# A change to a kernel

A Trainium2 kernel in raw Bass. Each change is traced through the code before it is run; then its result is given, and at the end why.

## The inputs

From the reference program:

~~~python
D_MODEL = 2048
BATCH = 1
SEQ = 256
DEPTH = 1
GRID_W = 64
MIX_WIDTH = D_MODEL
NA_WIDTH = D_MODEL // 4
NA_HEAD_DIM = 64
NA_HEADS = NA_WIDTH // NA_HEAD_DIM
NA_WIN_ROWS = 8
NA_WIN_COLS = 16
RW_WIDTH = 3 * D_MODEL // 8
RW_HEAD_DIM = 64
RW_HEADS = RW_WIDTH // RW_HEAD_DIM
DECAY_LORA = 64
ICLR_LORA = 64
GATE_LORA = 128
RET_WIDTH = MIX_WIDTH - NA_WIDTH - RW_WIDTH
RET_HEAD_DIM = 128
RET_HEADS = RET_WIDTH // RET_HEAD_DIM
RET_CHUNK = 128
NA_IN_COLS = 3 * NA_WIDTH
RW_IN_COLS = 3 * RW_WIDTH + 2 * DECAY_LORA + 2 * ICLR_LORA + GATE_LORA
RET_IN_COLS = 4 * RET_WIDTH
IN_COLS = NA_IN_COLS + RW_IN_COLS + RET_IN_COLS
D_FF = 4 * D_MODEL
NORM_EPS = 1e-6
LNX_EPS = 64e-5
kernel_name = 'hybrid_natten_rwkv7_retention_encoder'
_drawn_inputs = setup_inputs
def setup_inputs(seed: int = 0) -> dict:
    key = jax.random.key(seed)
    ks = jax.random.split(key, 24)
    f32 = jnp.float32
    def nrm(k, shape, scale):
        return jax.random.normal(k, shape, f32) * scale
    def gain(k, shape, base=1.0):
        return base + 0.05 * jax.random.normal(k, shape, f32)
    return {
        'x': nrm(ks[0], (BATCH, SEQ, D_MODEL), 1.0),
        'pre_mix_g': gain(ks[1], (DEPTH, D_MODEL)),
        'w_in': nrm(ks[2], (DEPTH, D_MODEL, IN_COLS), D_MODEL ** -0.5),
        'na_rpb': nrm(ks[3], (DEPTH, NA_HEADS, 2 * NA_WIN_ROWS - 1, 2 * NA_WIN_COLS - 1), 0.5),
        'rw_mu_prev': jax.random.uniform(ks[4], (DEPTH, RW_IN_COLS), f32, 0.0, 0.5),
        'rw_mu_next': jax.random.uniform(ks[5], (DEPTH, RW_IN_COLS), f32, 0.0, 0.5),
        'rw_w0': jax.random.uniform(ks[6], (DEPTH, 2, RW_WIDTH), f32, -4.0, 1.0),
        'rw_w2': nrm(ks[7], (DEPTH, 2, DECAY_LORA, RW_WIDTH), 0.5 * DECAY_LORA ** -0.5),
        'rw_a0': nrm(ks[8], (DEPTH, 2, RW_WIDTH), 0.5),
        'rw_a2': nrm(ks[9], (DEPTH, 2, ICLR_LORA, RW_WIDTH), 0.5 * ICLR_LORA ** -0.5),
        'rw_k_k': gain(ks[10], (DEPTH, RW_WIDTH), 0.85),
        'rw_k_a': gain(ks[11], (DEPTH, RW_WIDTH), 1.0),
        'rw_r_k': nrm(ks[12], (DEPTH, RW_HEADS, RW_HEAD_DIM), 0.1),
        'rw_g2': nrm(ks[13], (DEPTH, GATE_LORA, RW_WIDTH), GATE_LORA ** -0.5),
        'rw_lnx_g': gain(ks[14], (DEPTH, RW_WIDTH)),
        'rw_lnx_b': nrm(ks[15], (DEPTH, RW_WIDTH), 0.02),
        'w_out': nrm(ks[16], (DEPTH, MIX_WIDTH, D_MODEL), MIX_WIDTH ** -0.5),
        'post_mix_g': gain(ks[17], (DEPTH, D_MODEL)),
        'pre_mlp_g': gain(ks[18], (DEPTH, D_MODEL)),
        'w_up': nrm(ks[19], (DEPTH, D_MODEL, D_FF), D_MODEL ** -0.5),
        'w_down': nrm(ks[20], (DEPTH, D_FF, D_MODEL), D_FF ** -0.5),
        'post_mlp_g': gain(ks[21], (DEPTH, D_MODEL)),
    }
def setup_inputs(seed=0):
    import zlib
    import numpy as np
    out = dict(_drawn_inputs(seed))
    spreads = {}
    factors = {'rw_w2': 2.84, 'rw_k_k': 4.04, 'rw_lnx_b': 5.356}
    for name, (base, spread) in spreads.items():
        noise = np.random.default_rng([zlib.crc32(name.encode()), seed]).standard_normal(out[name].shape)
        drawn = base * np.exp(spread * noise) if base else spread * noise
        out[name] = __import__('jax').numpy.asarray(drawn.astype(out[name].dtype))
    for name, factor in factors.items():
        out[name] = (out[name] * factor).astype(out[name].dtype)
    return out
~~~

## The kernel

This version passes the check below. Parts that the changes do not touch are left out, as marked.

~~~python
from contextlib import ExitStack
import math
import numpy as np
import concourse.bass as bass
from concourse import mybir
ALU = mybir.AluOpType
ACT = mybir.ActivationFunctionType
F32 = mybir.dt.float32
F32R = mybir.dt.float32r
AX_X = mybir.AxisListType.X
P = 128
T = 256
TT = T // P
D = 2048
KT = D // P
NA_W, RW_W, RET_W = D // 4, 3 * D // 8, 3 * D // 8
NA_HEADS, NA_HD = NA_W // 64, 64
GRID_W, ROWS, WIN = 64, T // 64, 16
NA_T, RW_CT, RET_CT = 3 * NA_W // P, RW_W // P, RET_W // P
# ... lines 20 to 25 left out
C = 64
NC = T // C
LEVELS = [2, 4, 8, 16, 32]
# ... lines 29 to 31 left out
HALF_KT = KT // 2
RAW = 4
# ... lines 34 to 45 left out
GROUP_OF = {ct: n // 2 for n, ct in enumerate(RW_ORDER)}
def group_tiles(g):
    if g < RW_GROUPS:
        return list(range(2 * g, min(2 * g + 2, RW_T)))
    return [RW_T + 2 * (g - RW_GROUPS), RW_T + 2 * (g - RW_GROUPS) + 1]
def group_of_tile(n):
    return n // 2 if n < RW_T else RW_GROUPS + (n - RW_T) // 2
def column_of_tile(n):
    if n < RW_T:
        return NA_T + RW_ORDER[n]
# ... lines 56 to 62 stand in the diff
MIX_DEPTHS = 19 * KT // 2
def depths_before():
    def spread(first, depths, gaps):
        return [first + depths * n // gaps for n in range(gaps)]
    tail = DEPTHS - MIX_DEPTHS - LAST_DEPTHS - TAIL_DEPTHS
    dense = DENSE_STEP * DENSE_GAPS
    done = spread(0, dense, DENSE_GAPS)
    done += spread(dense, tail - dense, RW_CT * TURN_GAPS)
    done += spread(tail, TAIL_DEPTHS, TAIL_GAPS)
# ... lines 72 to 81 left out
for _n, _w in (("g1", KT), ("g2", KT), ("mup", RW_T), ("mun", RW_T), ("w0", 2 * RW_CT), ("a0", 2 * RW_CT),
# ... lines 83 to 92 left out
CST, CST_N = offsets(("ident", P), ("ones", P), ("bm", 4 * P), ("off", (len(LEVELS) + 1) * C), ("eye", C), ("keep", T))
LATE, LATE_N = offsets(("flip", P), ("win", GRID_W), ("turn", P), ("cos", T), ("sin", T))
def constants():
    c = np.zeros((P, CST_N), np.float32)
    late = np.zeros((P, LATE_N), np.float32)
    def put(name, a):
        dst, (lo, hi) = (c, CST[name]) if name in CST else (late, LATE[name])
        dst[:, lo:hi] = a.reshape(P, -1)
# ... lines 101 to 121 left out
    off = np.stack([(j // (2 * m) == t // (2 * m)) & (j // m != t // m) for m in [1] + LEVELS], 1)
# ... lines 123 to 140 left out
def layer(nc, x, pre_mix_g, w_in, na_rpb, rw_mu_prev, rw_mu_next, rw_w0, rw_w2, rw_a0, rw_a2, rw_k_k, rw_k_a,
          rw_r_k, rw_g2, rw_lnx_g, rw_lnx_b, w_out, post_mix_g, pre_mlp_g, w_up, w_down, post_mlp_g,
          cst_d, late_d, decay_d, out):
    with ExitStack() as ctx:
# ... lines 145 to 149 left out
        w_hi = sb("w_hi", [P, SPLIT, HALF], F32R)
        w_lo = sb("w_lo", [P, SPLIT, HALF], F32R)
        act_hi = sb("act_hi", [P, KT, T], F32R)
        act_lo = sb("act_lo", [P, KT, T], F32R)
        u_hi, u_lo = act_hi[:, 0:U_RING], act_lo[:, 0:U_RING]
        cst = sb("cst", [P, CST_N])
        vec = sb("vec", [P, VEC_N])
        small = sb("small", [P, 256])
        ARENA = 32896
# ... lines 159 to 164 stand in the diff
        def const(name):
            return cst[:, CST[name][0]:CST[name][1]]
        def vect(name):
            return vec[:, VEC[name][0]:VEC[name][1]]
        ident, ones = const("ident"), const("ones")
        bm_mask = const("bm").rearrange("p (d e t) -> p d e t", d=2, e=2)
        off = const("off").rearrange("p (m t) -> p m t", t=C)
        eye = const("eye")
        keep = const("keep")
# ... lines 174 to 188 left out
        sig_w = cut(X1, 2, T)
        rate = cut(X1 + 512, 2, T)
        kkn = cut(X1 + 1024, T)
        kk_sq = cut(X1 + 1280, T)
        w2s = cut(X1 + 1536, RW_W)
        a2s = cut(X1 + 2304, RW_W)
        z_wd = cut(X1 + 3072, T)
        z_ad = cut(X1 + 3328, T)
# ... lines 197 to 219 left out
        for q, at in enumerate((Q0, Q1)):
# ... lines 221 to 226 left out
        def z_of(ct):
            if ct < 3 * RW_CT:
                return (zr, zk, zv)[ct // RW_CT][:, ct % RW_CT]
            return (z_wd, z_ad, z_gd)[ct - 3 * RW_CT]
# ... lines 231 to 235 left out
        bias = cut(Q0, NA_HEADS, TT, T)
# ... lines 237 to 276 left out
        s = {n: sem(n) for n in (
# ... lines 278 to 281 left out
            "lora_done", "lora_free", "wd_ready", "quarter_done", "kk_sqd", "kk_summed", "kk_root", "kk_ready",
            "cum_ready", "exp_ready", "kb_ready", "bonus_in", "kd_scaled", "kd_ready", "kd_summed", "v_copied", "tilde_ready", "again_ready", "bm_done",
            "bkt_done", "vb_done", "bm_ready", "bkt_ready", "v_taken", "bonus_out", "query_ready", "zd_ready", "zt_ready", "zt_first", "p0_low", "p0_high",
# ... lines 285 to 296 left out
            counter[0] += 1
            ins.then_inc(s[name], 1)
            eng.wait_ge(s[name], counter[0])
        def run(pieces):
            for piece in pieces:
                piece()
        def nothing():
            pass
        def stage_a(gap, feed, tilde, products, level, chunk, starts, closing=(), tail=()):
# ... lines 306 to 327 stand in the diff
                if n in starts:
                    run(named[starts[n]])
            for t in range(RW_CT):
                turn(t)
            for n in range(NC):
                g, u, state = chunk(RW_CT - 1, 1, n)
                g()
                gap()
                u()
                run(closing[2 + 2 * n:4 + 2 * n])
                gap()
# ... lines 339 to 349 stand in the diff
        def drained(eng, j):
            eng.wait_ge(s["bank_free"], RW_GROUPS + j // 2 + 1)
        def due(depth):
            return next(g for g in range(len(DONE)) if DONE[g] >= min(depth, DEPTHS))
        assert due(16 * (RW_T + 32) + DRAIN_LAG) > gap_of_turn(RW_CT - 1, -2)
        assert due(16 * (RW_T + 30) + DRAIN_LAG) > gap_of_turn(RW_CT - 2, 2)
        assert due(16 * (RW_T + 28) + DRAIN_LAG) > gap_of_turn(RW_CT - 3, 0)
        for i in range(RET_CT):
            assert due(KT * (RW_T + (NA_T + 2 * RET_CT + i) // 2 * 2 + 2) + DRAIN_LAG) < gap_of_mix(i), i
# ... lines 359 to 367 left out
        def _(sp):
# ... lines 369 to 383 left out
            def fetch(h):
# ... lines 385 to 387 left out
                dst = raw[:, h % RAW, :]
                if len(src.shape) == 3:
                    dst = dst.rearrange("p (k c) -> p k c", k=HALF_KT)
                sp.dma_start(dst, src).then_inc(raw_in[h % RAW], 16)
# ... lines 392 to 399 left out
            for i in range(ROWS):
                half = GRID_W * (i % 2)
                for r in range(ROWS):
                    src = bass.AP(tensor=na_rpb.tensor, offset=(r - i + 7) * 31 + WIN - 1 - (GRID_W - 1),
                                  ap=[[1, GRID_W], [15 * 31, NA_HEADS], [1, GRID_W]])
                    dst = bias[half:half + GRID_W, :, i // 2, r * GRID_W:(r + 1) * GRID_W]
                    sp.dma_start(dst, src).then_inc(s["bias_in"], 16)
# ... lines 407 to 419 left out
            for t in range(TT):
                for j in range(2):
                    cols = slice(j * HALF, (j + 1) * HALF)
                    sp.wait_ge(s["o_ready"], 2 * t + j + 1)
                    sp.dma_start(out[0, t * P:(t + 1) * P, cols], o_sb[:, t, cols]).then_inc(s["out_written"], 16)
            sp.wait_ge(s["out_written"], 16 * 2 * TT)
        @block.gpsimd
        def _(pool):
            for _ in range(2):
                pool.sem_inc(s["relu_free"], 1)
            pool.wait_ge(s["h_lo"], KT)
# ... lines 431 to 437 stand in the diff
                    pool.wait_ge(s["tilde_ready"], 2 * t + d)
                    pool.tensor_tensor(bn, kkn, rate[:, d], ALU.mult).then_inc(s["kb_ready"], 1)
                def first():
                    pool.wait_ge(s["pad_free"], 3 + max(GROUP_OF[K_(t)], GROUP_OF[V_(t)]))
                    for d in range(2):
                        pool.wait_ge(s["kd_scaled"], 2 * t + (d + 1))
                        pool.tensor_tensor(kd[:, d], kd[:, d], zk[:, t], ALU.mult).then_inc(s["kd_ready"], 1)
                    key_rate(0)
                def bonus():
# ... lines 447 to 462 left out
                return [first, bonus_and_queries, lambda: key_rate(1), nothing, lambda: queries(1), nothing]
            def products(t, p, steps, early):
                if t == RW_CT - 1:
                    pool.wait_ge(s["kb_ready"], 2 * RW_CT)
                    pool.wait_ge(s["tilde_ready"], 2 * RW_CT)
                    pool.dma_start(g2s, rw_g2[0]).then_inc(s["g2_in"], 16)
                def first_inverse(d):
                    pool.wait_ge(s["bm_ready"], 4 * t + (2 * d + 2))
                    half = slice(d * NC, (d + 1) * NC)
                    if d == 0:
                        pool.wait_ge(s["query_ready"], 2 * t + 2)
                        for e in range(2):
                            h = slice(e * C, e * C + C)
                            last = pool.tensor_tensor(p1s[h, half], bms[p][h, e * NC:(e + 1) * NC, h],
                                                      off[h, 0].unsqueeze(1).broadcast_to([C, NC, C]), ALU.mult)
                        last.then_inc(s["p0_low"], 1)
                        pool.wait_ge(s["p0_low"], t + 1)
                    else:
                        pool.wait_ge(s["p0_high"], t + 1)
                    pool.tensor_tensor(zt[:, half], p1s[:, half], eye.unsqueeze(1).broadcast_to([P, NC, C]),
                                       ALU.add).then_inc(s["zt_first"], 1)
                first_inverse(0)
# ... lines 485 to 491 stand in the diff
                run(steps)
                run(between)
                run(behind)
            def chunk(b, q, n):
                def decay_state():
                    pool.wait_ge(s["s_ready"], 3 * b + n)
                    for d in range(2):
                        c = n if d == 0 else NC - 1 - n
                        last = pool.tensor_scalar(state_dec[:, d], state[:, d], ec[q][:, d, c:c + 1], None, ALU.mult)
                    last.then_inc(s["dec_ready"], 1)
                return decay_state if n in (1, 2) else nothing, nothing, nothing
            stage_a(nothing, feed, tilde, products, level, chunk, STARTS)
# ... lines 504 to 506 left out
            for h in range(NA_HEADS):
                b_h = bias[:, h].rearrange("p t (r c) -> p (t r) c", c=GRID_W)
                pool.tensor_tensor(b_h, b_h, win, ALU.add).then_inc(s["bias_ready"], 1)
            pool.wait_ge(s["y_added"], 2 * RW_CT)
            for i in range(RET_CT):
                drained(pool, NA_T + RET_CT + i)
                pool.wait_ge(s["qk_ready"], 2 * i)
                for n, src in enumerate((ret_q(i), ret_k(i))):
                    pool.tensor_tensor(qk_cos[:, n], src, late_const("cos"), ALU.mult).then_inc(s["rot_in"], 1)
            for q in range(UP_GROUPS):
                pool.wait_ge(s["bank_free"], GROUPS + q + 1)
                dst = u[:, 2 * q:2 * q + 2].rearrange("p a t -> p (a t)")
                pool.tensor_tensor(dst, relu_t[:, q % 2], relu_t[:, q % 2], ALU.mult).then_inc(s["relu_free"], 1)
        @block.vector
        def _(dve):
# ... lines 522 to 527 left out
            for t in range(TT):
# ... lines 529 to 531 left out
                for j in range(2):
                    cols = slice(j * HALF, (j + 1) * HALF)
# ... lines 534 to 538 left out
            nxt(dve.tensor_scalar(small[:, 64:64 + RW_T], vect("mup"), -1.0, 1.0, ALU.mult, ALU.add))
            dve.tensor_tensor(small[:, 64:64 + RW_T], small[:, 64:64 + RW_T], vect("mun"), ALU.subtract).then_inc(
                s["coef_ready"], 1)
            dve.tensor_scalar(small[:, 32:32 + RW_CT], vect("ka"), -1.0, 1.0, ALU.mult, ALU.add)
            dve.tensor_scalar(small[:, 48:48 + RW_CT], vect("kk"), -1.0, None, ALU.mult).then_inc(s["coef_ready"], 1)
            def split_h(gain, blocks=range(KT)):
                for k in blocks:
                    dve.wait_ge(s["h_hi"], gain[1] + k + 1)
                    dve.scalar_tensor_tensor(act_lo[:, k], bank[2 + k % 6][:, 0:T], vect(gain[0])[:, k:k + 1],
# ... lines 548 to 557 left out
            def shift(g):
                tiles = group_tiles(g)
                dve.wait_ge(s["bank_free"], g + 1)
                for mu, at in (("mup", 0), ("mun", 2)):
                    for j, n in enumerate(tiles):
                        ct = RW_ORDER[n]
                        z = z_of(ct)
                        last = dve.scalar_tensor_tensor(z, zpad[:, g % 2, j, at:at + T], vect(mu)[:, ct:ct + 1], z,
# ... lines 566 to 572 left out
            def gap():
                done = DONE[at["gap"]]
                while at["shift"] < RW_GROUPS and KT * (group_tiles(at["shift"])[-1] + 1) + SHIFT_LAG <= done:
                    shift(at["shift"])
                    at["shift"] += 1
                while at["lo"] < OUT_H and HALF_KT * (at["lo"] - SPLIT + 1) + LO_LAG <= reached(at["gap"]):
                    lo(at["lo"])
                    at["lo"] += 1
                at["gap"] += 1
            def crossed(dst, src, name):
                half = slice(NC, 2 * NC)
                for e in range(2):
                    h, o = slice(e * C, e * C + C), slice((1 - e) * C, (2 - e) * C)
                    last = dve.transpose(dst[o, half].rearrange("p n t -> p (n t)"),
                                         src[h, half].rearrange("p n t -> p (n t)"))
                last.then_inc(s[name], 1)
            def transposed(dst, src, d, name):
                half = slice(d * NC, (d + 1) * NC)
                dve.transpose(dst[:, half].rearrange("p n t -> p (n t)"), src[:, half].rearrange("p n t -> p (n t)")).then_inc(
                    s[name], 1)
            def feed(t):
                def kk_norm():
                    dve.wait_ge(s["kk_root"], t + 1)
                    dve.wait_ge(s["kb_ready"], 2 * t)
                    dve.wait_ge(s["query_ready"], 2 * t)
                    nxt(dve.tensor_scalar(kk_ss, kk_ss, 1e-12, None, ALU.max))
# ... lines 599 to 605 stand in the diff
                    s_i = sig_w[:, d]
                    if t == 0 and d == 0:
                        dve.wait_ge(s["consts_in"], 16)
                    dve.wait_ge(s["lora_free"], 4 * t + (2 * d + 1))
                    dve.wait_ge(s["exp_ready"], 6 * t + 3 * d)
                    dve.tensor_tensor_scan(cs, keep, s_i, 0.0, ALU.mult, ALU.add).then_inc(s["cum_ready"], 1)
                    dve.wait_ge(s["cum_ready"], 5 * t + (2 * d + 1))
                    if d == 0:
                        dve.tensor_tensor(ce, cs, s_i, ALU.subtract).then_inc(s["cum_ready"], 1)
# ... lines 615 to 630 left out
            def products(t, p, steps, early):
                r_i, v_i = zr[:, t], zv[:, t]
                def bonus():
                    dve.wait_ge(s["kd_summed"], t + 1)
                    dve.scalar_tensor_tensor(tmp, tmp, vect("rk")[:, t:t + 1], r_i, ALU.mult, ALU.mult).then_inc(
# ... lines 636 to 643 left out
                def first_inverse(d):
                    half = slice(d * NC, (d + 1) * NC)
                    if d:
                        dve.wait_ge(s["bm_ready"], 4 * t + 4)
                        for e in range(2):
                            h, o = slice(e * C, e * C + C), slice((1 - e) * C, (2 - e) * C)
# ... lines 650 to 663 left out
                steps[0]()
                gap()
                run(early[0])
# ... lines 667 to 669 left out
                steps[1]()
                first_transposed(0)
                gap()
                run(early[1])
                take_bonus()
                first_transposed(1)
                steps[2]()
                gap()
                run(early[2])
# ... lines 679 to 687 stand in the diff
                    dve.wait_ge(s["p1_done"], 10 * t + (2 * n + d + 1))
                    dve.tensor_tensor(p1s[:, half], bank[4 + d][:, 0:T].rearrange("p (n t) -> p n t", t=C),
                                      off[:, n + 1].unsqueeze(1).broadcast_to([P, NC, C]),
                                      ALU.mult).then_inc(s["p1_ready"], 1)
                def take_q(d):
                    half = slice(d * NC, (d + 1) * NC)
                    q_ps = bank[4 + d][:, T:2 * T].rearrange("p (n t) -> p n t", t=C)
                    dve.wait_ge(s["q_done"], 10 * t + (2 * n + d + 1))
                    if n < len(LEVELS) - 1:
                        dve.tensor_tensor(zd[:, half], q_ps, zd[:, half], ALU.add).then_inc(s["zd_ready"], 1)
                        dve.wait_ge(s["zd_ready"], 10 * t + (2 * (n + 1) + d + 1))
                        if d and n < len(LEVELS) - 2:
                            crossed(zt, zd, "zt_ready")
                        else:
                            transposed(zt, zd, d, "zt_ready")
                    else:
                        dve.tensor_tensor(az[p][:, half], q_ps, zt[:, half], ALU.add).then_inc(s["z_ready"], 1)
                take_p(0)
                take_p(1)
                run(steps[:1])
                gap()
                run(between)
                take_q(0)
                take_q(1)
                run(steps[1:])
                gap()
                run(behind)
            def chunk(b, q, n):
                gy = [bank[e][:, 0:2 * C].rearrange("p (d v) -> p d v", d=2) for e in range(2)]
                both = slice(n, 2 * NC - n, 2 * NC - 1 - 2 * n)
# ... lines 718 to 739 left out
                def add_y():
# ... lines 741 to 745 left out
                    order = slice(NC - 1 - n, n + 1, 2 * n - NC + 1)
# ... lines 747 to 752 left out
            def norm_steps(tiles, count):
                cols = slice(tiles.start * NC, tiles.stop * NC)
# ... lines 755 to 777 left out
            stage_a(gap, feed, tilde, products, level, chunk, STARTS, closing=norm_steps(slice(0, RW_CT - 1), 1))
            gap()
            run(norm_steps(slice(RW_CT - 1, RW_CT), 2))
            for t in range(RW_CT):
                dve.wait_ge(s["yt_done"], t // 2 + 1)
                nxt(dve.tensor_scalar(y_rw[:, t], yt_bank[t // 2][:, (t % 2) * T:(t % 2 + 1) * T],
                                      vect("lg")[:, t:t + 1], vect("lb")[:, t:t + 1], ALU.mult, ALU.add))
# ... lines 785 to 890 left out
            def add_half(dst, t, j, rs, name):
                cols = slice(j * HALF, (j + 1) * HALF)
                dve.scalar_tensor_tensor(dst[:, t, cols], y_sb[:, t, cols], rs, x1[:, t, cols], ALU.mult,
                                         ALU.add).then_inc(s[name], 1)
            def scale_h(t):
# ... lines 896 to 899 left out
                for j in range(2):
                    cols = slice(j * HALF, (j + 1) * HALF)
# ... lines 902 to 933 left out
        def _(act):
            for name, v in (("g1", pre_mix_g), ("g2", pre_mlp_g), ("mup", rw_mu_prev), ("mun", rw_mu_next),
                            ("w0", rw_w0.rearrange("l d c -> l (d c)")), ("a0", rw_a0.rearrange("l d c -> l (d c)")),
# ... lines 937 to 942 left out
            for t in range(TT):
# ... lines 944 to 946 left out
                act.activation(small[:, 4 + t:5 + t], small[:, t:t + 1], ACT.Sqrt, bias=eps, scale=1.0 / D).then_inc(
                    s["sq_done"], 1)
            act.wait_ge(s["vec_ready"], 1)
            def split_h(gain, blocks=range(KT)):
                for k in blocks:
                    act.wait_ge(s["xt_done"], gain[1] + k + 1)
                    act.activation(act_hi[:, k], bank[2 + k % 6][:, 0:T], ACT.Copy,
                                   scale=vect(gain[0])[:, k:k + 1]).then_inc(s["h_hi"], 1)
# ... lines 955 to 963 left out
            def to_zs(g):
# ... lines 965 to 969 left out
                for j, n in enumerate(tiles):
                    ct = RW_ORDER[n]
                    last = act.activation(z_of(ct), ps[:, j * T:(j + 1) * T], ACT.Copy, scale=small[:, 64 + ct:65 + ct])
                last.then_inc(s["bank_free"], 1)
            def to_nr(g):
                tiles = group_tiles(g)
                j = tiles[0] - RW_T
                act.wait_ge(s["gemm_half"], 2 * (tiles[-1] + 1))
                if j + 1 >= ZPAD_TILE:
                    act.wait_ge(s["pad_free"], 2 + RW_GROUPS)
                if MAIN_T <= j < MAIN_T + 4:
                    act.wait_ge(s["bonus_out"], j - MAIN_T + 2)
                    act.wait_ge(s["v_copied"], j - MAIN_T + 2)
                if j >= MAIN_T + 4:
                    act.wait_ge(s["lora_done"], 2 * RW_CT)
                if j >= MAIN_T + 6:
                    act.wait_ge(s["tilde_ready"], 2 * RW_CT)
                    act.wait_ge(s["query_ready"], 2 * RW_CT)
                    act.wait_ge(s["kd_summed"], RW_CT)
                act.activation(cut(nr_at(j), 2 * T), bank[6 + g % 2], ACT.Copy).then_inc(s["bank_free"], 1)
            at = {"gap": 0, "hi": 1, "drain": 0}
            def drain_until(depth):
                while at["drain"] < GROUPS and KT * (group_tiles(at["drain"])[-1] + 1) <= depth:
                    if at["drain"] < RW_GROUPS:
                        to_zs(at["drain"])
                    else:
                        to_nr(at["drain"])
# ... lines 997 to 999 left out
            def gap():
                done = DONE[at["gap"]]
                drain_until(done - DRAIN_LAG)
                while at["hi"] < OUT_H and HALF_KT * (at["hi"] - SPLIT + 1) + HI_LAG <= reached(at["gap"]):
                    hi(at["hi"])
                    at["hi"] += 1
                at["gap"] += 1
            def feed(t):
                def square():
                    act.wait_ge(s["pad_free"], 3 + GROUP_OF[K_(t)])
                    act.wait_ge(s["kk_summed"], t)
                    act.activation(kk_sq, zk[:, t], ACT.Square, scale=vect("kk")[:, t:t + 1]).then_inc(s["kk_sqd"], 1)
                def root():
                    act.wait_ge(s["kk_summed"], t + 1)
                    act.wait_ge(s["tilde_ready"], 2 * t)
                    act.activation(kk_ss, bank[2][:, 0:T], ACT.Sqrt).then_inc(s["kk_root"], 1)
# ... lines 1016 to 1037 stand in the diff
                        act.wait_ge(s["kd_summed"], t)
                        act.wait_ge(s["tilde_ready"], 2 * t)
                        act.wait_ge(s["lora_free"], 4 * t + 4)
                        for e in range(2):
                            act.activation(kd[:, e], rate[:, e], ACT.Identity, bias=small[:, 32 + t:33 + t],
                                           scale=vect("ka")[:, t:t + 1]).then_inc(s["kd_scaled"], 1)
                    act.wait_ge(s["cum_ready"], 5 * t + (3 * d + 2))
                    act.wait_ge(s["query_ready"], 2 * t + d)
                    if d == 1:
                        act.wait_ge(s["tilde_ready"], 2 * t + 1)
# ... lines 1048 to 1056 left out
                return [lambda: decays(0), nothing, lambda: again(0), lambda: decays(1), nothing, lambda: again(1)]
            def products(t, p, steps, early):
                steps[0]()
                gap()
                run(early[0])
                steps[1]()
                gap()
                run(early[1])
                act.wait_ge(s["vb_done"], t + 1)
                uv_d = uv[p].rearrange("p (d c) e v -> p d c e v", d=2)
                v_ps = bank[2][:, 0:T].rearrange("p (c v) -> p c v", v=C)
                for d in range(2):
                    act.activation(uv_d[C:P, d, :, 0, :], v_ps[C:P], ACT.Copy)
                    last = act.activation(uv_d[0:C, d, :, 1, :], v_ps[0:C], ACT.Copy)
                last.then_inc(s["v_taken"], 1)
                act.wait_ge(s["bkt_done"], t + 1)
                for e in range(2):
                    act.activation(bkt[p][:, e], bank[4 + e].rearrange("p (n k) -> p n k", k=C), ACT.Copy).then_inc(
                        s["bkt_ready"], 1)
                steps[2]()
                gap()
                run(early[2])
# ... lines 1079 to 1087 stand in the diff
                run(between)
                run(steps[1:])
                gap()
                run(behind)
            def chunk(b, q, n):
                gy = [bank[e][:, 0:2 * C].rearrange("p (d v) -> p d v", d=2) for e in range(2)]
                both = slice(n, 2 * NC - n, 2 * NC - 1 - 2 * n)
                def g():
                    act.wait_ge(s["gy_done"], 4 * b + (n + 1))
# ... lines 1097 to 1101 left out
                def y():
# ... lines 1103 to 1106 left out
                    order = slice(n, NC - n, NC - 1 - 2 * n)
# ... lines 1108 to 1111 left out
            def root(tiles, count):
# ... lines 1113 to 1119 left out
            stage_a(gap, feed, tilde, products, level, chunk, STARTS,
                    closing=[nothing] * 5 + [lambda: root(slice(0, RW_CT - 1), 1)],
                    tail=[lambda n=n: take_gate(n) for n in range(3)])
            gap()
            root(slice(RW_CT - 1, RW_CT), 2)
# ... lines 1125 to 1129 left out
            def turn(i):
                attend = i < NA_T // 3
                if attend:
                    act.wait_ge(s["mx_ready"], i + 1)
                    for e in range(2):
                        for t in range(TT):
                            n = 2 * e + t
                            act.activation(sx[:, e, t], scores[:, e, t], ACT.Exp, bias=small[:, 160 + n:161 + n],
# ... lines 1138 to 1189 left out
            act.activation(silu_s, ret_g, ACT.Sigmoid).then_inc(s["silu_sig"], 1)
# ... lines 1191 to 1199 left out
            def half_squares(j, src, out, base, rs, count, sums_done, part_done, root_done):
# ... lines 1201 to 1203 left out
                if j == 0:
                    act.activation(rs, total, ACT.Identity, bias=eps, scale=1.0 / D).then_inc(s[part_done], 1)
                else:
                    act.wait_ge(s[part_done], count + 1)
                    act.activation(rs, total, ACT.Sqrt, bias=rs, scale=1.0 / D).then_inc(s[root_done], 1)
# ... lines 1209 to 1251 left out
        def _(pe):
# ... lines 1253 to 1270 left out
            def depth(dst, h, kt):
# ... lines 1272 to 1275 left out
                pe.matmul(dst, wh, act_hi[:, kt], start=kt == 0, stop=False)
                pe.matmul(dst, wh, act_lo[:, kt], start=False, stop=False)
                last = pe.matmul(dst, wl, act_hi[:, kt], start=False, stop=kt == KT - 1)
# ... lines 1279 to 1281 left out
            def gap():
                g = at_gap[0]
                for x in range(DONE[g], DONE[g + 1]):
                    n, kt = x // KT, x % KT
                    q = group_of_tile(n)
                    first = group_tiles(q)[0] == n
                    if n == 0:
                        pe.wait_ge(s["h_lo"], max(kt + 1, 11))
                    if kt == 0 and first and q >= 2:
                        pe.wait_ge(s["bank_free"], q - 1)
# ... lines 1292 to 1320 stand in the diff
                def key_products(d):
                    pe.wait_ge(s["tilde_ready"], 2 * t + (d + 1))
                    pe.wait_ge(s["query_ready"], 2 * t + (d + 1))
                    pe.wait_ge(s["again_ready"], 2 * t + (d + 1))
                    for c in range(NC):
                        for e in range(2):
                            h = slice(e * C, e * C + C)
                            last = pe.matmul(bank[4 + e][:, c * P:(c + 1) * P], bk[h, d, c, e * C:e * C + P],
                                             ar[p][h, d, c, e * C:e * C + P], start=True, stop=True)
                    last.then_inc(s["bm_done"], 1)
                def bonus_and_v():
# ... lines 1332 to 1336 left out
                    for c in range(NC):
                        for e in range(2):
                            h, o = slice(e * C, e * C + C), slice((1 - e) * C, (2 - e) * C)
# ... lines 1340 to 1344 left out
                steps[0]()
                gap()
                run(early[0])
                pe.wait_ge(s["bm_ready"], 4 * t + 2)
                key_products(1)
                steps[1]()
                gap()
                run(early[1])
                bonus_and_v()
                pe.wait_ge(s["bm_ready"], 4 * t + 4)
                for d in range(2):
                    for c in range(NC):
                        for e in range(2):
                            h = slice(e * C, e * C + C)
                            last = pe.transpose(bank[4 + e][:, (d * NC + c) * C:(d * NC + c + 1) * C],
                                                bk[h, d, c, e * C:e * C + P], ident[h, h])
                last.then_inc(s["bkt_done"], 1)
                steps[2]()
                gap()
                run(early[2])
# ... lines 1365 to 1374 stand in the diff
                    for m in range(NC):
                        for d in range(2):
                            for e in range(2):
                                h, o = slice(e * C, e * C + C), slice((1 - e) * C, (2 - e) * C)
                                yield m, d, e, h, o if d and crossing else h
                def make_p():
                    pe.wait_ge(s["zd_ready"], 10 * t + (2 * n + 2))
                    for m, d, e, h, to in tiles():
                        last = pe.matmul(bank[4 + d][to, m * C:(m + 1) * C], bms[p][h, (2 * d + e) * NC + m, h],
                                         zd[h, d * NC + m], start=True, stop=True)
                        if m == NC - 1 and e == 1:
                            last.then_inc(s["p1_done"], 1)
                def make_q():
                    if n == 0:
                        pe.wait_ge(s["zt_first"], 2 * t + 2)
                    else:
                        pe.wait_ge(s["zt_ready"], 8 * t + 2 * n)
                    pe.wait_ge(s["p1_ready"], 10 * t + (2 * n + 2))
                    by, of = (zt, p1s) if crossing else (p1s, zt)
                    for m, d, e, h, at in tiles():
                        last = pe.matmul(bank[4 + d][h, T + m * C:T + (m + 1) * C], by[at, d * NC + m],
                                         of[at, d * NC + m], start=True, stop=True)
                        if m == NC - 1 and e == 1:
                            last.then_inc(s["q_done"], 1)
                make_p()
                run(steps[:1])
                gap()
                run(between)
                make_q()
                run(steps[1:])
                gap()
                run(behind)
            def chunk(b, q, n):
# ... lines 1408 to 1410 left out
                def v_part(m):
                    slot = (0, 1) if m < 2 else (1, 0)
                    for d in range(2):
                        c = (m, NC - 1 - m)[d]
                        for e in range(2):
                            h, o = slice(e * C, e * C + C), slice((1 - e) * C, (2 - e) * C)
# ... lines 1417 to 1420 left out
                def g():
# ... lines 1422 to 1430 left out
                    if n:
                        pe.wait_ge(s["s_ready"], 3 * b + n)
                        pe.wait_ge(s["v_part"], 3 * b + n)
                        for d in range(2):
                            for e in range(2):
                                h = slice(e * C, e * C + C)
# ... lines 1437 to 1439 left out
                def u():
                    pe.wait_ge(s["g_low"], 4 * b + (n + 1))
                    pe.wait_ge(s["g_high"], 4 * b + (n + 1))
                    for d in range(2):
                        for e in range(2):
                            h = slice(e * C, e * C + C)
# ... lines 1446 to 1448 left out
                    if n:
                        for d in range(2):
                            for e in range(2):
                                h, o = slice(e * C, e * C + C), slice((1 - e) * C, (2 - e) * C)
                                pe.matmul(gy[e][o, at[d]], ar[q][h, d, cd[d], C:2 * C], state[h, d], start=d == 0,
                                          stop=False, skip_group_check=True)
                def state_and_y():
# ... lines 1456 to 1464 left out
                    for d in range(2):
                        for e in range(2):
                            o = slice((1 - e) * C, (2 - e) * C)
# ... lines 1468 to 1480 left out
            def turn_y(tiles):
                for t in tiles:
                    for c in range(NC):
                        for e in range(2):
                            h, o = slice(e * C, e * C + C), slice((1 - e) * C, (2 - e) * C)
# ... lines 1486 to 1494 left out
            stage_a(gap, feed, tilde, products, level, chunk, PE_STARTS,
# ... lines 1496 to 1508 left out
            def attention_scores(i):
                pe.wait_ge(s["q_ready"], i + 1)
                for e in range(2):
                    h = slice(e * C, e * C + C)
                    pe.matmul(bank[2 + e], flip, bias[:, i * 2 + e].rearrange("p t k -> p (t k)"),
# ... lines 1514 to 1526 left out
            def turn(i):
# ... lines 1528 to 1531 left out
                for n, src in enumerate((ret_q(i), ret_k(i))):
# ... lines 1533 to 1592 left out
            def rows(n, lhs_hi, lhs_lo, first=False, final=False):
                def part(t, j):
                    h = 2 * n + j
                    tokens = slice(t * P, (t + 1) * P)
# ... lines 1597 to 1656 left out
~~~

## The check

Each version is built for the chip and then run in the instruction-level simulator with its race detector on. The run must end, and the outputs must be finite and agree with the reference within bounds. A version can fail by a data race, a semaphore race, a deadlock, NaN or inf, wrong values, a read of memory that it has not written, or a refusal by the build. The simulator fills memory that was never written with NaN and refuses most reads of bytes that still belong to an earlier tile.

## Change 1, to the kernel above

~~~diff
--- before.py
+++ after.py
@@ -56,7 +56,8 @@
     return n - RW_T if n - RW_T < NA_T else n
 DEPTHS = KT * W_IN_T
 DENSE_STEP, DENSE_GAPS = 8, 2 * RW_T
-TURN_GAPS, TAIL_GAPS = 5 + 2 * len(LEVELS), 3 * NC
+KEY_GAPS = 4
+TURN_GAPS, TAIL_GAPS = KEY_GAPS + 2 * len(LEVELS), 3 * NC
 TAIL_DEPTHS, LAST_DEPTHS = 4 * TAIL_GAPS, 24
 ATTEND_GAPS, RETAIN_GAPS = 6, 3
 MIX_GAPS = 1 + NA_T // 3 * ATTEND_GAPS + (RET_CT - NA_T // 3) * RETAIN_GAPS
@@ -159,6 +160,7 @@
         arena = sb("arena", [P, ARENA])
         psum = ctx.enter_context(nc.psum_tensor("psum", [P, 8, 512], F32))
         bank = [psum[:, b] for b in range(8)]
+        LORA_BANK = [2, 4]
         scores = psum[:, 2:4].rearrange("p e (t k) -> p e t k", t=TT)
         yt_bank = [bank[2], bank[4], bank[5]]
         gate_bank = [bank[2], bank[4], bank[5]]
@@ -306,22 +308,22 @@
             def turn(t):
                 p = t % 2
                 steps = [step for n in range(NC) for step in chunk(t - 1, 1 - p, n)] if t else [nothing] * 3 * NC
-                early, between, behind = [()] * 5, [()] * 5, [()] * 5
+                early, between, behind = [()] * KEY_GAPS, [()] * 5, [()] * 5
                 if t < RW_CT - 1:
-                    square, root, lora_first, lora_second, norm = feed(t + 1)
+                    square, root, lora, norm = feed(t + 1)
                     tl = tilde(t + 1, 1 - p)
-                    early = [(root,), (), (norm, lora_first), (lora_second,), (tl[0],)]
+                    early = [(root,), (), (norm, lora), (tl[0],)]
                     between = [(), (), (), (), (tl[3],)]
                     behind = [(), (), (), tl[1:3], tl[4:6]]
                     square()
                 else:
                     behind[4] = closing[0:2]
-                products(t, p, steps[:5], early)
+                products(t, p, steps[:KEY_GAPS], early)
                 for n in range(len(LEVELS)):
-                    level(t, p, n, steps[5 + 2 * n:7 + 2 * n], between[n], behind[n])
-            square, root, lora_first, lora_second, norm = feed(0)
+                    level(t, p, n, steps[KEY_GAPS + 2 * n:KEY_GAPS + 2 * n + 2], between[n], behind[n])
+            square, root, lora, norm = feed(0)
             tl = tilde(0, 0)
-            named = {"square": (square,), "root": (root,), "lora_first": (lora_first,), "lora_second": (lora_second,),
+            named = {"square": (square,), "root": (root,), "lora": (lora,),
                      "norm": (norm,), "sums_0": (tl[0],), "keys_0": tl[1:3], "sums_1": (tl[3],), "keys_1": tl[4:6]}
             for n in range(DENSE_GAPS):
                 gap()
@@ -339,11 +341,11 @@
                 state()
                 run(tail[n:n + 1])
                 gap()
-        PE_STARTS = {15: "root", 19: "lora_first", 22: "lora_second"}
-        STARTS = {12: "square", 18: "root", 20: "norm", 21: "lora_first", 24: "lora_second", 26: "sums_0", 29: "keys_0",
+        PE_STARTS = {15: "root", 19: "lora"}
+        STARTS = {12: "square", 18: "root", 20: "norm", 21: "lora", 26: "sums_0", 29: "keys_0",
                   31: "sums_1", 33: "keys_1"}
         def gap_of_turn(t, n):
-            return DENSE_GAPS + t * TURN_GAPS + 5 + 2 * n
+            return DENSE_GAPS + t * TURN_GAPS + KEY_GAPS + 2 * n
         def gap_of_mix(i):
             return DENSE_GAPS + RW_CT * TURN_GAPS + TAIL_GAPS + 2 + min(i, NA_T // 3) * ATTEND_GAPS + \
                 max(i - NA_T // 3, 0) * RETAIN_GAPS
@@ -431,7 +433,7 @@
             pool.dma_start(w2s, rw_w2.rearrange("l d r c -> (l d r) c")).then_inc(s["lora_in"], 16)
             pool.dma_start(a2s, rw_a2.rearrange("l d r c -> (l d r) c")).then_inc(s["lora_in"], 16)
             def feed(t):
-                return [nothing] * 5
+                return [nothing] * 4
             def tilde(t, p):
                 def key_rate(d):
                     pool.wait_ge(s["kk_ready"], t + 1)
@@ -485,7 +487,7 @@
                 steps[0]()
                 run(early[0])
                 first_inverse(1)
-                for n in range(1, 5):
+                for n in range(1, KEY_GAPS):
                     steps[n]()
                     run(early[n])
             def level(t, p, n, steps, between, behind):
@@ -599,7 +601,7 @@
                     nxt(dve.reciprocal(kk_ss, kk_ss))
                     dve.scalar_tensor_tensor(kkn, zk[:, t], small[:, 48 + t:49 + t], kk_ss, ALU.mult,
                                              ALU.mult).then_inc(s["kk_ready"], 1)
-                return [nothing] * 4 + [kk_norm]
+                return [nothing] * 3 + [kk_norm]
             def tilde(t, p):
                 r_i = zr[:, t]
                 def sums(d):
@@ -679,9 +681,6 @@
                 steps[3]()
                 gap()
                 run(early[3])
-                steps[4]()
-                gap()
-                run(early[4])
             def level(t, p, n, steps, between, behind):
                 def take_p(d):
                     half = slice(d * NC, (d + 1) * NC)
@@ -1016,22 +1015,19 @@
                     if t == 0:
                         act.wait_ge(s["pad_free"], 3)
                         act.activation(z_wd, z_wd, ACT.Tanh).then_inc(s["wd_ready"], 1)
-                def lora(d):
+                def lora():
                     act.wait_ge(s["cum_ready"], 5 * t)
                     act.wait_ge(s["kb_ready"], 2 * t)
-                    act.wait_ge(s["lora_done"], 2 * t + d + 1)
-                    for n, (dst, bias_name) in enumerate(((sig_w, "w0"), (rate, "a0"))):
-                        act.activation(dst[:, d], bank[2][:, n * T:(n + 1) * T], ACT.Sigmoid,
-                                       bias=vect(bias_name)[:, d * RW_CT + t:d * RW_CT + t + 1]).then_inc(
-                            s["lora_free"], 1)
-                def lora_first():
-                    lora(0)
-                def lora_second():
-                    lora(1)
+                    act.wait_ge(s["lora_done"], t + 1)
+                    for d in range(2):
+                        for n, (dst, bias_name) in enumerate(((sig_w, "w0"), (rate, "a0"))):
+                            act.activation(dst[:, d], bank[LORA_BANK[d]][:, n * T:(n + 1) * T], ACT.Sigmoid,
+                                           bias=vect(bias_name)[:, d * RW_CT + t:d * RW_CT + t + 1]).then_inc(
+                                s["lora_free"], 1)
                     if t == RW_CT - 1:
                         act.wait_ge(s["pad_free"], 2 + RW_GROUPS)
                         act.activation(z_gd, z_gd, ACT.Sigmoid)
-                return [square, root, lora_first, lora_second, nothing]
+                return [square, root, lora, nothing]
             def tilde(t, p):
                 def decays(d):
                     if d == 0:
@@ -1079,9 +1075,6 @@
                 steps[3]()
                 gap()
                 run(early[3])
-                steps[4]()
-                gap()
-                run(early[4])
             def level(t, p, n, steps, between, behind):
                 run(steps[:1])
                 gap()
@@ -1292,29 +1285,26 @@
                     depth(bank[6 + q % 2][:, 0:T] if first else bank[6 + q % 2][:, T:2 * T], x // HALF_KT, kt)
                 at_gap[0] += 1
             def feed(t):
-                def lora(d):
-                    h = slice(d * C, (d + 1) * C)
-                    for n, (w_s, z_s) in enumerate(((w2s, z_wd), (a2s, z_ad))):
-                        last = pe.matmul(bank[2][:, n * T:(n + 1) * T], w_s[h, t * P:(t + 1) * P], z_s[h], start=True,
-                                         stop=True)
-                    last.then_inc(s["lora_done"], 1)
                 def kk_sum():
                     if t == 0:
                         pe.wait_ge(s["consts_in"], 16)
                     pe.wait_ge(s["kk_sqd"], t + 1)
                     pe.wait_ge(s["lora_free"], 4 * t)
                     pe.matmul(bank[2][:, 0:T], ones, kk_sq, start=True, stop=True).then_inc(s["kk_summed"], 1)
-                def lora_first():
+                def lora():
                     if t == 0:
                         pe.wait_ge(s["wd_ready"], 1)
                         pe.wait_ge(s["lora_in"], 32)
                     pe.wait_ge(s["kk_root"], t + 1)
                     pe.wait_ge(s["bonus_out"], t)
-                    lora(0)
-                def lora_second():
-                    pe.wait_ge(s["lora_free"], 4 * t + 2)
-                    lora(1)
-                return [nothing, kk_sum, lora_first, lora_second, nothing]
+                    pe.wait_ge(s["bkt_ready"], 2 * t)
+                    for n, (w_s, z_s) in enumerate(((w2s, z_wd), (a2s, z_ad))):
+                        for d in range(2):
+                            h = slice(d * C, (d + 1) * C)
+                            last = pe.matmul(bank[LORA_BANK[d]][:, n * T:(n + 1) * T], w_s[h, t * P:(t + 1) * P],
+                                             z_s[h], start=True, stop=True)
+                    last.then_inc(s["lora_done"], 1)
+                return [nothing, kk_sum, lora, nothing]
             def tilde(t, p):
                 return [nothing] * 6
             def products(t, p, steps, early):
@@ -1365,10 +1355,9 @@
                 steps[3]()
                 gap()
                 run(early[3])
-                steps[4]()
-                gap()
-                run(early[4])
                 pe.wait_ge(s["bkt_ready"], 2 * t + 2)
+                if t < RW_CT - 1:
+                    pe.wait_ge(s["lora_free"], 4 * (t + 1) + 4)
             def level(t, p, n, steps, between, behind):
                 crossing = n < len(LEVELS) - 1
                 def tiles():
~~~

### Trace

1. The hunks, in order.
- Constants: `KEY_GAPS = 4`; `TURN_GAPS` falls from 15 to 14.
- Layer setup: `LORA_BANK = [2, 4]`, PSUM banks 2 and 4.
- `stage_a`: `early` has 4 entries; `feed` returns four pieces; chunk steps are sliced at 4.
- `PE_STARTS`, `STARTS`, `gap_of_turn`: one `lora` start each; offset 4.
- Pool: `feed` gives 4 nothings; the products loop is `range(1, KEY_GAPS)`.
- Vector: `feed` gives 3 nothings plus `kk_norm`; one step/gap/early block goes.
- Scalar: one `lora`, waiting `lora_done >= t + 1`, reads both banks, four `lora_free` increments; one block goes.
- Tensor: one `lora` writes both banks, one `lora_done` increment per tile, new wait on `bkt_ready`; a `lora_free` wait before the levels; one block goes.

2. Do gap and step counts agree? `RW_CT` = 768/128 = 6 and `RW_T` = 21 (2688/128). The dense part runs 42 gaps. Each turn runs 4 gaps in `products` and 2 in each of 5 levels, 14 in all, equal to `TURN_GAPS`. The tail is 12. `steps` has 12 entries: `[:4]`, then level 0 takes 4:6, level 3 takes 10:12, and level 4 takes an empty slice. Nothing is dropped or run twice.

3. Do the build's assertions still hold? `DEPTHS` = 16*57 = 912, and the turns end at depth 912-152-24-48 = 688, at gap 42+84 = 126. The tail ends at depth 736, at gap 138. Depths 848, 816 and 784 lie beyond that, so `due` exceeds 138, while `gap_of_turn(5, -2)` = 42+70+4-4 = 112. The mix assertion compares two gap numbers that both lose 6 (`DRAIN_LAG` is left out, but the depths it is added to start at 752, past the tail). These assertions close.

4. Can bank 4 be overwritten while still read? In turn t the Tensor queue puts the transposes into bank 4, incrementing `bkt_done`; the Scalar copies increment `bkt_ready` twice a turn. `lora` for tile t+1 waits `pe.wait_ge(s["bkt_ready"], 2 * t)` with its own t, that is 2(t+1) = both copies of turn t. Turn 0 gives 2, turn 4 gives 10. Closed by that wait. After it, `pe.wait_ge(s["lora_free"], 4 * (t + 1) + 4)` keeps `make_p` off banks 4 and 5 until all four sigmoids have read. For t = 5 there is no next tile, and the `if` skips it.

5. And for the first tile? The 16 blocks of `split_h` rotate over `bank[2 + k % 6]`, so bank 4 is last used at k = 14. The Tensor engine reaches dense gap 19 at depth 152, long after `pe.wait_ge(s["h_lo"], max(kt + 1, 11))` passed 16 at kt = 15. Later, `key_products(0)` needs `tilde_ready`, which follows the decays; `decays` has `act.wait_ge(s["lora_free"], 4 * t + 4)`. Bank 4 is read out first.

6. Is bank 2 safe against V? `bonus_and_v` stands before `steps[2]` and `lora` after. On the Scalar queue the copies with `v_taken` precede those with `bkt_ready`; the Trainium skill's ScalarE/VectorE strict FIFO statement (PSUM page) orders them, so `bkt_ready` at 2(t+1) also covers the V copies. `bonus_out` is waited too. No open access there.

7. Do the `lora_free` numbers match? The nested loop gives sig d0, rate d0, sig d1, rate d1, in that order. `sums(d)` waits `4 * t + (2 * d + 1)`: 1 for d = 0, 3 for d = 1, exactly the sigmoid of that d. `kk_sum` waits `4 * t`: right. Overwriting `sig_w` and `rate` is held by `cum_ready >= 5 * t` and `kb_ready >= 2 * t`, both d at once, as printed.

8. Does moving `tl[0]` to `early[3]` close a cycle? All engines place it there; Scalar's `lora` lies in `early[2]`, after `square` and `root`. Its wait on `lora_done` is met by Tensor's `early[2]`, whose waits (`kk_root`, `bonus_out`, `bkt_ready`) come from earlier pieces of Scalar and Vector. Tensor's new wait on `lora_free` at the end of `products` is met by Scalar's `early[2]`. For t = 5, `pad_free >= 2 + RW_GROUPS` comes from `shift`, driven by dense progress, not by this piece. No cycle here.

9. Who else waits on `lora_done`? The semaphore is now incremented once per tile: `last.then_inc(s["lora_done"], 1)` stands outside both loops, so after tile 0 it is 1, after tile 3 it is 4, after tile 5 it is 6. The new reader `t + 1` agrees. But `to_nr` is in no hunk and still has:
`if j >= MAIN_T + 4:` `act.wait_ge(s["lora_done"], 2 * RW_CT)`.
That demands 12. Before, `lora_first` and `lora_second` each incremented it, 2*6 = 12; now the largest value it can take is 6.

10. Is that branch taken? The definition of `MAIN_T` is left out. The non-RW tiles number 57-21 = 36, so j takes 0, 2, ..., 34. The printed assertions use `RW_T + 28`, `+ 30` and `+ 32` for late drains, which fit thresholds at `MAIN_T` = 28 and `MAIN_T + 4` = 32; the code also has a stricter branch for `MAIN_T + 6`, which would be j = 34. So the last groups enter it. `drain_until` reaches them in the mix gaps or after, when their depths are done.

11. What follows? The Scalar queue stops at the wait for 12 with `lora_done` at 6. `bank_free` for that group is never incremented, and everything after on Scalar never issues: the rest of retention, the later norms, output. No other printed increment of `lora_done` exists, so no schedule escapes. The wait is an ordinary threshold, so the build may let it through and the simulation stops without an end.

12. Weighing: PSUM reuse, slices and gap counts hold. The one fault is the stale threshold of 12 in `to_nr` against a new maximum of 6, certain on every schedule once a late group drains. No race or wrong value was found ahead of it. The forecast is a hang.

Verdict before the run: it deadlocks (chance of passing: 3 in 100).

### Result

The version deadlocked.

~~~text
DeadlockException: Deadlock detected!
simulate(): machine quiescent with 43 timeline(s) still parked — deadlock:
  core 0 I-11181: parked on SemWait { wait: SyncWait { sync_type: semaphore, id: 191, ant_name: Some("p_ready"), wait_mode: sem_ge_imm, wait_value: Some(10), wait_reg: None }, receive_overhead_ns: 29 }
  core 0 I-11199
~~~

## Trying a fix

Step 9 found it: `to_nr` waits for 12 on `lora_done`, which ends at 6. The cut message shows I-11181 parked on `p_ready` at 10, likely downstream of that Scalar stop. The threshold must become `RW_CT`; no other printed wait on `lora_done` is stale.

~~~diff
--- before.py
+++ after.py
@@ -981,5 +981,5 @@
                     act.wait_ge(s["v_copied"], j - MAIN_T + 2)
                 if j >= MAIN_T + 4:
-                    act.wait_ge(s["lora_done"], 2 * RW_CT)
+                    act.wait_ge(s["lora_done"], RW_CT)
                 if j >= MAIN_T + 6:
                     act.wait_ge(s["tilde_ready"], 2 * RW_CT)
~~~

The sixth increment of `lora_done` sits on the last of tile 5's four matmuls, so a wait for `RW_CT` is met and still means that every read by the `lora` products is over. No later increment follows. The remaining risk is a race or wrong value in the mix or output part, which the stopped run never reached; those parts use counts that the change leaves alone, so a pass is likely. Chance of passing: 90 in 100.

The patched version passed the check.

The run confirms that the wait in `to_nr` was the fault, and the patch cures it: 6 still stands for every `lora` matmul, and nothing is given up. The run was not on a chip. The forecast's "which the stopped run never reached" is too broad: 736 depths are done when the tail ends and the rest run after it, so Scalar likely stopped inside the mix part.

## Why change 1 failed

The deciding rule comes from the code: a `wait_ge` above the sum of all increments is never met. In the passing kernel the same line was met because `lora_first` and `lora_second` each incremented the semaphore. The Trainium skill's hang page lists an unsatisfiable set of semaphore waits as a usual cause of hangs, so a chip would stall too (not run).

The trace in hindsight. Step 9 decided it. Step 10 gives the range of j rightly, but its fit to the assertions is false: `drain_until` counts `[-1] + 1`, so `RW_T + 28`, `+ 30` and `+ 32` are the groups at j = 26, 28 and 30, which do not fit thresholds at `MAIN_T` = 28 and 32, nor the last branch at j = 34. They would fit `MAIN_T` = 24, but its definition is left out. The step's conclusion, that late groups enter the branch, stands: the result and the one-line repair settle that the branch is taken. The patched version's pass also settles that the bank 2 and 4 reuse, the gap counts and the `early` order raise no fault in the simulator; for the chip that settles nothing. The trace named no second fault, and none showed.

To carry over. When a change alters how often a semaphore is incremented per pass, search every engine for waits on it, including lines outside the diff, and compare each threshold with the count that the awaited increment now brings: a threshold above the total is never met, and one that is too low passes early.
